# A change to a kernel

A Trainium2 kernel in Tile for eight cores. Each change is traced through the code before it is run; then its result is given, and at the end why.

## The inputs

From the reference program:

~~~python
D_MODEL = 1024
BATCH = 1
SEQ = 1024
DEPTH = 1
N_META = 16
D_CONV = D_MODEL
CONV_WIDTH = 31
N_HEADS = 8
HEAD_DIM = 128
N_KV_HEADS = 2
N_IDX_HEADS = 8
IDX_DIM = 64
TOPK_MAX = 256
D_FF = 2816
FFN_CONV_WIDTH = 3
ROPE_THETA = 10000.0
Q_BLOCK = 128
EPS = 1e-6
META_BONUS = 1e30
COLS = (
    2 * D_CONV,
    N_HEADS * HEAD_DIM,
    N_KV_HEADS * HEAD_DIM,
    N_KV_HEADS * HEAD_DIM,
    N_IDX_HEADS * IDX_DIM,
    IDX_DIM,
    N_IDX_HEADS,
    2 * D_MODEL,
)
D_IN_PROJ = sum(COLS)
kernel_name = "hybrid_conformer_dsa_gated_block"
_drawn_inputs = setup_float32
def setup_float32(seed: int = 0) -> dict:
    key = jax.random.key(0)
    ks = jax.random.split(key, 20)
    f32 = jnp.float32
    def nrm(k, shape, scale):
        return jax.random.normal(k, shape, f32) * scale
    def gain(k, shape):
        return 1.0 + 0.05 * jax.random.normal(k, shape, f32)
    return {
        "x": jax.random.normal(ks[0], (BATCH, SEQ, D_MODEL), f32),
        "meta_tokens": nrm(ks[1], (N_META, D_MODEL), 1.0),
        "mix_norm_g": gain(ks[2], (DEPTH, D_MODEL)),
        "w_in": nrm(ks[3], (DEPTH, D_MODEL, D_IN_PROJ), D_MODEL ** -0.5),
        "conv_ln_g": gain(ks[4], (DEPTH, D_CONV)),
        "conv_ln_b": nrm(ks[5], (DEPTH, D_CONV), 0.01),
        "conv_dw_w": nrm(ks[6], (DEPTH, CONV_WIDTH, D_CONV), CONV_WIDTH ** -0.5),
        "conv_dw_b": nrm(ks[7], (DEPTH, D_CONV), 0.01),
        "conv_pw_out": nrm(ks[8], (DEPTH, D_CONV, D_MODEL), D_CONV ** -0.5),
        "attn_w_o": nrm(ks[9], (DEPTH, N_HEADS * HEAD_DIM, D_MODEL), (N_HEADS * HEAD_DIM) ** -0.5),
        "w_merge_out": nrm(ks[10], (DEPTH, D_MODEL, D_MODEL), D_MODEL ** -0.5),
        "ffn_norm_g": gain(ks[11], (DEPTH, D_MODEL)),
        "ffn_up": nrm(ks[12], (DEPTH, D_MODEL, 2 * D_FF), D_MODEL ** -0.5),
        "ffn_dw_w": nrm(ks[13], (DEPTH, FFN_CONV_WIDTH, 2 * D_FF), FFN_CONV_WIDTH ** -0.5),
        "ffn_dw_b": nrm(ks[14], (DEPTH, 2 * D_FF), 0.01),
        "ffn_down": nrm(ks[15], (DEPTH, D_FF, D_MODEL), D_FF ** -0.5),
        "final_norm_g": gain(ks[16], (D_MODEL,)),
    }
def setup_float32(seed=0):
    import zlib
    import numpy as np
    out = dict(_drawn_inputs(seed))
    spreads = {}
    factors = {'conv_ln_g': 2.789, 'conv_ln_b': 8.0, 'conv_dw_b': 8.0, 'ffn_dw_b': 8.0}
    for name, (base, spread) in spreads.items():
        noise = np.random.default_rng([zlib.crc32(name.encode()), seed]).standard_normal(out[name].shape)
        drawn = base * np.exp(spread * noise) if base else spread * noise
        out[name] = __import__('jax').numpy.asarray(drawn.astype(out[name].dtype))
    for name, factor in factors.items():
        out[name] = (out[name] * factor).astype(out[name].dtype)
    return out
def setup_inputs():
    return {k: jnp.asarray(v).astype(jnp.bfloat16) for k, v in setup_float32(0).items()}
~~~

## The kernel

This version passes the check below. Parts that the changes do not touch are left out, as marked.

~~~python
import numpy as np
import ml_dtypes
from concourse.libnrt import PhysicalAddress, get_dma_mask_from_physical, logical_to_physical_core_id
from concourse import mybir
import concourse.bass as bass
AF = mybir.ActivationFunctionType
ALU = mybir.AluOpType
AX = mybir.AxisListType
F32 = mybir.dt.float32
I32 = mybir.dt.int32
BF = mybir.dt.bfloat16
GROUPS = [list(range(8))]
AXES = ("core_a", "core_b", "hbm")
D = 1024
S = 1024
NM = 16
DFF = 2816
EPS = 1e-6
NEG = -1e30
NB = 9
NW = 6
NE = 8
# ... lines 23 to 25 left out
LAG = 7
GQ = (2, 3, 4, 5)
ON_ACT = (2, 4, 5, 6)
TOPK = 256
def input_shard_spec():
    return {
        "x": (None, AXES, None),
        "conv_dw_w": (None, None, AXES),
        "conv_dw_b": (None, AXES),
    }
def _bf(a):
    return np.ascontiguousarray(np.asarray(a, np.float32).astype(ml_dtypes.bfloat16))
def _tables():
# ... lines 39 to 57 left out
    cs = []
    for half in (64, 32):
        inv = 10000.0 ** (-np.arange(half) / half)
        ang = pos[None, :] * inv[np.arange(128) % half][:, None]
        cs += [np.cos(ang), np.sin(ang)]
    t["cs"] = _bf(np.stack(cs, 1))
# ... lines 64 to 89 left out
def kernel(tc, ins, outs):
    nc = tc.nc
    T = {k: nc.inline_tensor(v, name="tab_" + k) for k, v in _tables().items()}
    w_in = ins["w_in"][0]
    def kview(w):
        return w.rearrange("(k p) c -> p k c", p=128)
    from contextlib import ExitStack
    with ExitStack() as es:
        P = es.enter_context(tc.sbuf_pool(name="pers", bufs=1))
        W = es.enter_context(tc.sbuf_pool(name="wts", bufs=NW))
        PS = es.enter_context(tc.psum_pool(name="ps", bufs=1))
        es_e = ExitStack()
        E = es_e.enter_context(tc.sbuf_pool(name="early", bufs=1))
        L = es_e.enter_context(tc.sbuf_pool(name="late", bufs=1))
        def b1(dt=F32):
            return PS.tile([128, 512 if dt == F32 else 1024], dt, tag="b1", bufs=4, name="b1")
        def b2():
            return PS.tile([128, 1024], F32, tag="b2", bufs=2, name="b2")
        KEEP = {"mats", "ft", "dwT", "gfb", "ki_all", "kv_all", "hT_all", "ga_rx", "gb_rx", "c_rx", "hb_rx",
                "sTb", "h3", "rs", "sg2", "fo", "fs", "warm", "sel", "hb_tx", "vA", "lnh", "xT", "kTm", "vm"}
        LATE = {"csq", "ls", "zc", "zT", "mb", "qT", "vb", "osb", "oT", "mix", "att", "ssq", "sT", "sg2", "rs", "lmeta",
                "qm", "ml", "m8", "mp", "mpT", "pm", "pmT"}
        def SYNC():
            return mybir.DependencyInfo(mybir.DependencyClass.Sync, mybir.DependencyReason.DATA)
        def follow(later, earlier):
            tc.add_manual_dep(later.ins, earlier.ins.name,
                              mybir.DependencyInfo(mybir.DependencyClass.NoSync, mybir.DependencyReason.DATA),
                              reason="issue order")
        def pt(shape, dt, name):
            return (P if name in KEEP else L if name in LATE else E).tile(shape, dt, name=name)
        mm = nc.tensor.matmul
        V, A, G = nc.vector, nc.scalar, nc.gpsimd
        ET = mybir.EngineType
# ... lines 123 to 127 left out
        def load(dst, src, lag=2, dep=None):
            i = nc.sync.dma_start(out=dst, in_=src)
            if len(big) >= lag:
                tc.add_manual_dep(i.ins, big[-lag].ins.name, SYNC(), reason="pace")
            if dep is not None:
                tc.add_manual_dep(i.ins, dep.ins.name, SYNC(), reason="order")
            big.append(i)
        def wtile(shape, pool=None, tag="w", bufs=None):
            t = (pool or W).tile([128, 4096], BF, tag=tag, name="w", **({"bufs": bufs} if bufs else {}))
            n = int(np.prod(shape[1:]))
            v = t[:, 0:n]
            if len(shape) == 3:
                return v.rearrange("p (a b) -> p a b", a=shape[1])
            return v.rearrange("p (a b c) -> p a b c", a=shape[1], b=shape[2])
# ... lines 142 to 149 left out
        V.memset(warm[:], 1.0)
        A.activation(warm[:, 0:1], warm[:, 1:2], AF.Abs_reciprocal_sqrt)
        w_qi = E.tile([128, 8, 584], BF, tag="bg", name="w_qi")
        nc.sync.dma_start(out=w_qi[:, :, 512:584], in_=wi[:, :, 4096:4168])
        mats = pt([128, 6, 128], BF, "mats")
        A.dma_start(out=mats[:], in_=T["mats"][:, :, :])
# ... lines 156 to 159 left out
        A.dma_start(out=cs[:, 2:4, 16:144], in_=T["cs"][:, 2:4, bass.ds(pid_a * 128 + 16, 128)])
        ft = pt([128, 64], F32, "ft")
        nc.sync.dma_start(out=w_qi[:, 0:4, 0:512], in_=wi[:, 0:4, 3584:4096])
        nc.sync.dma_start(out=w_qi[:, 4:8, 0:512], in_=wi[:, 4:8, 3584:4096])
        pid = nc.sync.partition_id()
        nc.sync.dma_start(out=ft[:], in_=T["f"][:, :])
        nc.sync.dma_start(out=cs[:, 0:2, 16:144], in_=T["cs"][:, 0:2, bass.ds(pid * 128 + 16, 128)])
        vecA = pt([32, 128], BF, "vecA")
        vecG = pt([8, 128], BF, "vecG")
        vecB = pt([128, 2, 128], BF, "vecB")
        dummy = E.tile([128, 512], BF, tag="xs", bufs=2, name="dummy")
# ... lines 171 to 173 left out
        def heat(n, first=False):
            ps = b1()
            d = dummy[:] if first else mats[:, 0:4, :].rearrange("p a b -> p (a b)")
            for _ in range(n):
                mm(ps[:], lhsT=d[:, 0:128], rhs=d, start=True, stop=True)
        def rows(v):
            return v.flatten().rearrange("(r c) -> r c", c=128)
        fw = rows(ins["ffn_dw_w"][:, :, :])
        for (dst, src) in ((vecG[:], rows(ins["mix_norm_g"][:, :])),
                           (vecA[0:8, :], rows(ins["mix_norm_g"][:, :])),
                           (vecA[8:16, :], rows(ins["ffn_norm_g"][:, :])),
# ... lines 185 to 188 left out
                           (vecB[44:88, 1, :], rows(ins["ffn_dw_b"][:, :]))):
            G.dma_start(out=dst, in_=src)
        w_kv = wtile([128, 8, 512])
        nc.sync.dma_start(out=cs[:, :, 0:16], in_=T["cs"][:, :, 0:16])
        wk4 = E.tile([128, 512], BF, tag="sg", bufs=2, name="wk4")
        V.memset(wk4[0:36, :], 0.0)
        wk4 = wk4[:].rearrange("v (g p c) -> v g p c", g=4, p=4)
        brow = E.tile([128, 512], BF, tag="sa", bufs=2, name="brow")
# ... lines 197 to 199 left out
        nc.sync.dma_start(out=brow[0:1, :].rearrange("o (g p c) -> o g p c", g=4, p=4),
                          in_=ins["conv_dw_b"][:, :].rearrange("o (g c) -> o g c", g=4).unsqueeze(2)
                          .to_broadcast([1, 4, 4, 32]))
        w_tp = pt([128, 8, 4, 128], BF, "w_tp")
        TPC = (0, 1024, 4168, 5192)
        def load_tp(i, dep=None):
            load(w_tp[:, :, i, :], wi[:, :, bass.ds(pid * 128 + TPC[i], 128)], dep=dep)
# ... lines 207 to 209 left out
        hT_all = pt([128, 8, 8, 128], BF, "hT_all")
        ga_rx = pt([128, 8, 130], BF, "ga_rx")
        gb_rx = pt([128, 8, 130], BF, "gb_rx")
        c_rx = pt([128, 8, 130], BF, "c_rx")
        hb_rx = pt([128, 9, 16], BF, "hb_rx")
        fa = hT_all[:].rearrange("p r k c -> p r (k c)")
        cc = es.enter_context(tc.collective(
            replica_groups=GROUPS,
            shared_outs=[ki_all[:], kv_all[:], hT_all[:], ga_rx[:], gb_rx[:], c_rx[:], hb_rx[:]],
            sems=11))
        incs = {}
        def send(i, dst, src, **kw):
            incs[i] = cc.remote_dma_broadcast_einops(dst, src, remote_sem=cc.sems[i], **kw)
        def recv(i, dst):
            cc.wait_inc(cc.sems[i], incs[i], acquire=[dst])
        vA = pt([128, 32], F32, "vA")
        hT = pt([128, 8, 144], BF, "hT")
        xT = pt([128, 8, 130], BF, "xT")
        ss = pt([128, 8], F32, "ss")
        junk = [E.tile([128, 1072], BF, tag="s2", bufs=4, name="junk")[:, 0:D] for _ in range(2)]
        hh = [E.tile([128, 1072], BF, tag="s2", bufs=4, name="hh")[:, 0:D] for _ in range(2)]
# ... lines 231 to 236 left out
        A.activation(junk[0][:], xo[:], AF.Square, accum_out=ss[:, 0:1])
        A.activation(ss[:, 2:3], ss[:, 0:1], AF.Abs_reciprocal_sqrt, scale=1.0 / D, bias=eps[:])
        V.tensor_scalar(hh[0][:], xo[:], ss[:, 2:3], None, ALU.mult)
        A.activation(junk[1][0:16, :], xm[:], AF.Square, accum_out=ss[0:16, 4:5])
        A.activation(ss[0:16, 6:7], ss[0:16, 4:5], AF.Abs_reciprocal_sqrt, scale=1.0 / D, bias=eps[0:16, :])
        for half in range(2):
            tp = b1(BF)
            for k in range(4):
                kk = 4 * half + k
                nc.tensor.transpose(tp[:, k * 128:k * 128 + 128], hh[0][:, kk * 128:kk * 128 + 128], ident)
            if half:
                for k in range(4):
                    A.activation(hT[:, 4 + k, 16:144], tp[:, k * 128:k * 128 + 128], AF.Identity,
                                 scale=gmix[:, 4 + k:5 + k])
            else:
                V.tensor_tensor(hT[:, 0:4, 16:144], tp[:, 0:512].rearrange("p (k n) -> p k n", k=4),
                                gmix[:, 0:4].unsqueeze(2).to_broadcast([128, 4, 128]), ALU.mult)
        hT_own = pt([128, 8, 128], BF, "hT_own")
        heat(2)
        r_last = [None]
        def rope(ps, reps, fin, split=False):
            m = reps * 128
            xs = E.tile([128, 512], BF, tag="xs", bufs=2, name="xs")
# ... lines 260 to 263 left out
            t1 = E.tile([128, 512], BF, tag="t1", bufs=2, name="t1")
            t2 = E.tile([128, 512], BF, tag="t2", bufs=3, name="t2")
            def v3(a):
                return a[:, 0:m].rearrange("p (r n) -> p r n", r=reps)
            cb = cs[:, 2, 16:144].unsqueeze(1).to_broadcast([128, reps, 128])
            sb = cs[:, 3, 16:144].unsqueeze(1).to_broadcast([128, reps, 128])
            if split:
                yield
# ... lines 272 to 275 left out
        def rope_p(ps, n, w, c0, out):
            m = n * w
            def v3(a):
                return a[:, 0:m].rearrange("p (r n) -> p r n", r=n)
# ... lines 280 to 283 left out
            t2 = E.tile([128, 512], BF, tag="t2", bufs=3, name="t2")
            A.copy(t2[:, 0:m], rp[:, 0:m])
            cb = cs[:, 0, c0:c0 + w].unsqueeze(1).to_broadcast([128, n, w])
            sb = cs[:, 1, c0:c0 + w].unsqueeze(1).to_broadcast([128, n, w])
            yield
            G.tensor_tensor(out, out, cb, ALU.mult)
# ... lines 290 to 298 left out
        r_ki = rope(ps[:, 0:128], 1,
                    lambda a, b: V.tensor_tensor(ki_own[:].unsqueeze(1), a, b, ALU.add))
        next(r_ki)
        def qfin(t0):
            def f(a, b):
                for i in range(2):
                    V.tensor_tensor(qz[64 * i:64 * i + 64, 2 * t0 + i:2 * t0 + 4:2, :], a[64 * i:64 * i + 64],
                                    b[64 * i:64 * i + 64], ALU.add)
            return f
        r_qi = []
        for t0 in (0, 2):
# ... lines 310 to 321 left out
            next(r)
            r_qi.append(r)
            if t0 == 2:
                next(r_qi[0])
# ... lines 326 to 333 left out
        def wdiag(h):
            V.tensor_scalar(dgw[:, h, :], ident, widx[:, h:h + 1], None, ALU.mult)
        dwT = pt([128, 176], F32, "dwT")
        w4 = pt([128, 4, 36], BF, "w4")
        pz = PS.tile([128, 2048], BF, tag="b2", bufs=2, name="pz")
# ... lines 339 to 350 left out
        Dg = E.tile([128, 8, 584], BF, tag="bg", name="Dg")[:].rearrange("p a b -> p (a b)")[:, 0:4 * 36 * 32]
        Dg = Dg.rearrange("p (g v c) -> p g v c", g=4, v=36)
        def build_D(g):
            G.tensor_tensor(Dg[:, g], w4[:, g, :].unsqueeze(2).to_broadcast([128, 36, 32]),
                            delta.unsqueeze(1).to_broadcast([128, 36, 32]), ALU.mult)
        cm = pt([128, 1024], BF, "cm")
        load(cm[:], T["cm"][:, bass.ds(1024 - pid * 128, 1024)], dep=ki_done)
# ... lines 358 to 361 left out
        def load_q(i):
            for k in range(2):
                load(w_q[i][:, 4 * k:4 * k + 4, :], wi[:, 4 * k:4 * k + 4, 2048 + 512 * i:2560 + 512 * i])
# ... lines 365 to 370 left out
        vis = L.tile([128, 1024], BF, tag="pe", bufs=2, name="vis")
# ... lines 372 to 378 left out
        def dots_mm(u):
            p, i = divmod(u, 2)
            for h in (2 * p, 2 * p + 1):
                b = 64 * (h % 2)
                dps[h, i] = b1()
                mm(dps[h, i][:], lhsT=qz[b:b + 64, h, :], rhs=ki_all[b:b + 64, 4 * i:4 * i + 4, :],
                   start=True, stop=True)
        def dots_ev(u):
            p, i = divmod(u, 2)
            for h in (2 * p, 2 * p + 1):
                if i == 0:
                    rr[h] = E.tile([128, 1072], BF, tag="s2", bufs=4, name="relu")[:, 0:1024]
                o = rr[h][:, 512 * i:512 * i + 512]
                if h % 2 == 0 or u % 4 == 3:
                    A.activation(o, dps[h, i][:], AF.Relu)
                else:
                    V.tensor_scalar(o, dps[h, i][:], 0.0, None, ALU.max)
        def wsum(u):
            p, i = divmod(u, 2)
            for h in (2 * p, 2 * p + 1):
                mm(acc[:, 512 * i:512 * i + 512], lhsT=dgw[:, h, :], rhs=rr[h][:, 512 * i:512 * i + 512],
                   start=h == 0, stop=h == 7)
# ... lines 401 to 405 left out
        for p in range(4):
# ... lines 407 to 410 left out
            if p == 0:
                A.activation(w4[:], pz[:, 1344:1488].rearrange("p (g v) -> p g v", g=4), AF.Copy, scale=0.5)
                for g in range(4):
                    build_D(g)
            if p == 2:
                A.activation(vis[:], cm[:], AF.Relu, scale=2e-30, bias=warm[:, 1:2])
                V.tensor_tensor(hT[:, :, 0:16], pz[:, 0:128].rearrange("p (k n) -> p k n", k=8),
                                gmix.unsqueeze(2).to_broadcast([128, 8, 16]), ALU.mult)
            if p < 3:
                dots_mm(2 * p + 2)
# ... lines 421 to 424 left out
        A.copy(vA[:], pz[:, 1280:1312])
        A.activation(lnh[:], vA[:, 16:32], AF.Copy, scale=0.5)
        A.copy(xT[:, :, 0:2], pz[:, 1536:1664].rearrange("p (k n) -> p k n", k=8)[:, :, 14:16])
        es_v.close()
# ... lines 429 to 477 left out
        sz = L.tile([128, 1024], F32, tag="lm", bufs=2, name="sz")
        jk = L.tile([128, 1024], BF, tag="pT", bufs=2, name="jk")
# ... lines 480 to 482 left out
        K = float(TOPK - NM)
# ... lines 484 to 489 left out
        V.tensor_scalar(sg_, sg_, 1e-26, None, ALU.max)
        A.activation(dd, sg_, AF.Abs_reciprocal_sqrt)
        V.tensor_tensor(sg_, sg_, dd, ALU.mult)
        wn = pt([128, 20], F32, "wn")
        V.scalar_tensor_tensor(th, kd, sg_, mu, ALU.mult, ALU.add)
        V.tensor_scalar(wn[:], ft[:, 0:20], sg_, ksum, ALU.mult, ALU.mult)
        for n in range(NB):
            V.tensor_scalar(jk[:], sc[:], th, 0.0, ALU.is_ge, ALU.add, accum_out=cnt)
# ... lines 498 to 506 left out
        V.max(out=v8[:], in_=sz[:])
# ... lines 508 to 512 left out
        Xp = E.tile([128, 1072], BF, tag="s2", bufs=4, name="Xp")[:].rearrange("p (g t) -> p g t", g=4)
        G.memset(Xp[:, :, 0:8], 0.0)
        def tp_mm(i, blk):
            ps = b1()
            if blk < 2:
                for k in range(8):
                    mm(ps[:], lhsT=w_tp[:, k, i, :], rhs=hT_all[:, 4 * blk:4 * blk + 4, k, :], start=k == 0, stop=k == 7)
                return ps
            for k in range(8):
                mm(ps[:, 0:16], lhsT=w_tp[:, k, i, :], rhs=hT[:, k, 0:16], start=k == 0, stop=k == 7)
            return ps
        for blk in (2, 0, 1):
            n = 512 if blk < 2 else 16
            c0 = 16 + 512 * blk if blk < 2 else 0
            pg = tp_mm(1, blk)
            sg = E.tile([128, 512], BF, tag="sg", bufs=2, name="sg")
            A.activation(sg[:, 0:n], pg[:, 0:n], AF.Tanh, scale=0.5)
            if blk == 1:
                next(pend[6])
                next(pend[6])
            pa = tp_mm(0, blk)
            sa = E.tile([128, 512], BF, tag="sa", bufs=2, name="sa")
            A.copy(sa[:, 0:n], pa[:, 0:n])
            A.activation(sg[:, 0:n], sg[:, 0:n], AF.Copy, bias=1.0)
            G.tensor_tensor(hc[:, c0:c0 + n], sa[:, 0:n], sg[:, 0:n], ALU.mult)
            if blk == 0:
                for h0 in (0, 2, 4, 6):
# ... lines 540 to 542 left out
        def shift_in(g, p, eng):
            (A.copy if eng is A else eng.tensor_copy)(
                Xp[32 * p:32 * p + 32, g, 8:268],
                hc[32 * g:32 * g + 32, :].rearrange("c (t p) -> c p t", p=4)[:, p, :])
# ... lines 547 to 549 left out
        def load2(w):
            r = []
            for i in range(2):
                t = wtile([128, 8, 512])
                for k in range(2):
                    load(t[:, 4 * k:4 * k + 4, :], kview(w)[:, 4 * k:4 * k + 4, 512 * i:512 * i + 512])
                r.append(t)
            return r
        w_pw = load2(ins["conv_pw_out"][0])
# ... lines 559 to 567 left out
        def special():
            ps = b1()
            for h in range(8):
                mm(ps[:, 16 * h:16 * h + 16], lhsT=qT[:, h, 2:130], rhs=kTm[:, h // 4, :], start=True, stop=True)
            A.activation(lmeta[:], ps[:, 0:128].rearrange("p (h m) -> p h m", h=8), AF.Copy, scale=-c_s)
            V.tensor_reduce(mmax, lmeta[:], AX.X, ALU.min)
            qm = pt([128, 16], BF, "qm")
# ... lines 575 to 580 left out
            V.tensor_tensor(ml[:], ps[0:8, 0:32].rearrange("p (g m) -> p g m", g=2),
                            ft[0:8, 32:64].rearrange("p (g m) -> p g m", g=2), ALU.add)
            m8 = pt([8, 4], F32, "m8")
            V.tensor_reduce(m8[:, 0:2], ml[:], AX.X, ALU.max)
            V.tensor_tensor(ml[:], ml[:], m8[:, 0:2].unsqueeze(2).to_broadcast([8, 2, 16]), ALU.subtract)
            A.activation(ml[:], ml[:], AF.Exp, scale=c_s)
            yield
            V.tensor_reduce(m8[:, 2:4], ml[:], AX.X, ALU.add)
            V.reciprocal(m8[:, 2:4], m8[:, 2:4])
            mp = pt([8, 2, 16], BF, "mp")
            V.tensor_tensor(mp[:], ml[:], m8[:, 2:4].unsqueeze(2).to_broadcast([8, 2, 16]), ALU.mult)
            yield
            tp = b1(BF)
# ... lines 594 to 604 left out
        csq = L.tile([128, 8, 130], BF, tag="sq", name="csq")
        ls = pt([128, 4, 130], F32, "ls")
        lb = pt([128, 2, 130], BF, "lb")
        zc = L.tile([128, 8, 130], BF, tag="zo", name="zc")
        zT = pt([128, 8, 130], BF, "zT")
        def ln_sq():
            return G.tensor_tensor(csq[:, 0:4, :], c_rx[:, 0:4, :], c_rx[:, 0:4, :], ALU.mult)
        def ln_stats():
            st = b1()
            for k in range(8):
                mm(st[:, 0:130], lhsT=ones, rhs=c_rx[:, k, :], start=k == 0, stop=k == 7)
            for k in range(8):
                mm(st[:, 256:386], lhsT=ones, rhs=csq[:, k, :], start=k == 0, stop=k == 7)
            A.activation(ls[:, 0, :], st[:, 0:130], AF.Copy, scale=1.0 / D)
            A.activation(ls[:, 2, :], st[:, 256:386], AF.Copy, scale=1.0 / D)
        def ln_var():
            V.tensor_tensor(ls[:, 1, :], ls[:, 0, :], ls[:, 0, :], ALU.mult)
            V.tensor_tensor(ls[:, 1, :], ls[:, 2, :], ls[:, 1, :], ALU.subtract)
            V.tensor_scalar(ls[:, 1, :], ls[:, 1, :], 0.0, EPS, ALU.max, ALU.add)
        def ln_rs():
            v, y, t = ls[:, 1, :], ls[:, 3, :], ls[:, 2, :]
            V.tensor_scalar(y.bitcast(I32), v.bitcast(I32), 1, None, ALU.arith_shift_right)
            V.tensor_scalar(y.bitcast(I32), y.bitcast(I32), -1.0, 1597463007.0, ALU.mult, ALU.add)
            for _ in range(2):
                G.tensor_tensor(t, y, y, ALU.mult)
                G.tensor_tensor(t, t, v, ALU.mult)
                G.tensor_scalar(t, t, -0.5, 1.5, ALU.mult, ALU.add)
                i = G.tensor_tensor(y, y, t, ALU.mult)
            return i
        def ln_sub():
            G.tensor_tensor(zc[:], c_rx[:], ls[:, 0, :].unsqueeze(1).to_broadcast([128, 8, 130]), ALU.subtract)
        def ln_apply():
            ln_half(G, 1)
        def ln_half(eng, i):
            eng.tensor_tensor(zc[:, 4 * i:4 * i + 4, :], zc[:, 4 * i:4 * i + 4, :],
                              ls[:, 3, :].unsqueeze(1).to_broadcast([128, 4, 130]), ALU.mult)
        def ln_affine(k0, k1):
            for k in range(k0, k1):
                V.tensor_scalar(zc[:, k, :], zc[:, k, :], lnh[:, k:k + 1], lnh[:, 8 + k:9 + k], ALU.mult, ALU.add)
        def ln_tanh(i):
            A.activation(zT[:, 4 * i:4 * i + 4, :], zc[:, 4 * i:4 * i + 4, :], AF.Tanh)
        def ln_sum(i):
            V.scalar_tensor_tensor(zT[:, 4 * i:4 * i + 4, :], zT[:, 4 * i:4 * i + 4, :], 1.0,
                                   zc[:, 4 * i:4 * i + 4, :], ALU.add, ALU.mult)
        c_tx = pt([128, 8, 130], BF, "c_tx")
        def window(src, c0, w):
            v = src[:, c0:c0 + 1]
            return bass.AP(tensor=v.tensor, offset=v.offset, ap=[list(v.ap[0]), [32, 8], [1, w]])
        def shift_out(g, r, src, eng):
            q = 3 - r
            n = 33 if q >= 2 else 32
            c0 = 3 if q >= 2 else 4
            d0 = q - 2 if q >= 2 else q + 2
            (A.copy if eng is A else eng.tensor_copy)(
                c_tx[32 * g:32 * g + 32, :, d0:d0 + 4 * n - 3:4], window(src[32 * r:32 * r + 32, :], c0, n))
        g_tx = [pt([128, 8, 130], BF, "g_tx%d" % i) for i in range(2)]
        def gate(i, blk):
            pg = tp_mm(2 + i, blk)
            if blk < 2:
                A.activation(g_tx[i][:, 4 * blk:4 * blk + 4, 2:130],
                             pg[:].rearrange("p (r n) -> p r n", r=4), AF.Tanh, scale=0.5)
            else:
                A.activation(g_tx[i][:, :, 0:2], pg[:, 14:16].unsqueeze(1).to_broadcast([128, 8, 2]), AF.Tanh,
                             scale=0.5)
        def gate_q(q):
            ps = b1()
            for k in range(8):
                mm(ps[:, 0:256], lhsT=w_tp[:, k, 3, :], rhs=hT_all[:, 2 * q:2 * q + 2, k, :], start=k == 0, stop=k == 7)
            A.activation(g_tx[1][:, 2 * q:2 * q + 2, 2:130], ps[:, 0:256].rearrange("p (r n) -> p r n", r=2),
                         AF.Tanh, scale=0.5)
        for blk in (2, 0, 1):
            gate(0, blk)
        send(3, ga_rx[:], g_tx[0][:], rearrange="R p S c -> S p R c")
        def conv(g):
            ps = b1()
            mm(ps[:, 0:260], lhsT=brow[0:1, 128 * g:128 * g + 128], rhs=ones[0:1, 0:1].to_broadcast([1, 260]),
               start=True, stop=False)
            for t in range(9):
                mm(ps[:, 0:260], lhsT=Dg[:, g, 32 - 4 * t:36 - 4 * t, :].rearrange("p v c -> p (v c)"),
                   rhs=Xp[:, g, 8 - t:268 - t], start=False, stop=t == 8)
            if g != 1:
                for r in range(4):
                    shift_out(g, r, ps, V if g == 2 else A)
            else:
                cev = E.tile([128, 512], BF, tag="t1", bufs=2, name="cev")
                A.copy(cev[:, 0:260], ps[:, 0:260])
                for r in range(4):
                    shift_out(g, r, cev, G)
        def proj_T(w, rhs, fn, groups=((0, 3), (3, 3), (6, 2))):
            for (n0, n) in groups:
                ps = b1()
                for k in range(8):
                    for i in range(n):
                        c = n0 + i
                        mm(ps[:, 130 * i:130 * i + 130], lhsT=w[c // 4][:, k, (c % 4) * 128:(c % 4) * 128 + 128],
                           rhs=rhs[:, k, :], start=k == 0 and i == 0, stop=k == 7, skip_group_check=True)
                fn(n0, n, ps[:, 0:130 * n].rearrange("p (r n) -> p r n", r=n))
                yield
        mix = pt([128, 8, 130], BF, "mix")
        osb = L.tile([128, 8, 130], BF, tag="sq", name="osb")
        O = {}
        lps, pes, pTs, lms = {}, {}, {}, {}
        def logits(h):
            lp = lps[h] = b2()
            for i in range(2):
                mm(lp[:, 512 * i:512 * i + 512], lhsT=qT[:, h, 2:130],
                   rhs=kv_all[:, 4 * i:4 * i + 4, 128 * (h // 4):128 * (h // 4) + 128], start=True, stop=True)
        def ttr(h):
            lm = lms[h] = L.tile([128, 1024], F32, tag="lm", bufs=2, name="lm")
            V.tensor_tensor_reduce(lm[:], lps[h][:], mb[:], -c_s, mmax[:, h:h + 1], ALU.add, ALU.min, mxx[:, h:h + 1])
        def expo(h):
            pe = pes[h] = L.tile([128, 1024], BF, tag="pe", bufs=2, name="pe")
            A.activation(pe[:], lms[h][:], AF.Exp, bias=mxx[:, h:h + 1], scale=-1.0, accum_out=ssum[:, h:h + 1])
        def flip(h):
            tp = b1(BF)
            for k in range(8):
                nc.tensor.transpose(tp[:, 128 * k:128 * k + 128], pes[h][:, 128 * k:128 * k + 128], ident)
            pTs[h] = L.tile([128, 1024], BF, tag="pT", bufs=2, name="pT")
            (A.copy if h in ON_ACT else V.tensor_copy)(pTs[h][:], tp[:])
        def av(h):
            g = h // 4
            if g not in O:
                O[g] = b1()
            for k in range(8):
                mm(O[g][:, 128 * (h % 4):128 * (h % 4) + 128], lhsT=pTs[h][:, 128 * k:128 * k + 128],
                   rhs=kv_all[:, k, 256 + 128 * g:384 + 128 * g],
                   start=(k == 0 and h % 4 == 0), stop=False, skip_group_check=True)
        pm = pt([128, 8, 16], BF, "pm")
        pmT = pt([64, 2, 128], BF, "pmT")
        def fin_a(g):
            h0, h1 = 4 * g, 4 * g + 4
            V.tensor_tensor(lmeta[:, h0:h1, :], lmeta[:, h0:h1, :],
                            mxx[:, h0:h1].unsqueeze(2).to_broadcast([128, 4, 16]), ALU.subtract)
            A.activation(pm[:, h0:h1, :], lmeta[:, h0:h1, :], AF.Exp, scale=-1.0)
        def fin_a2(g):
            h0, h1 = 4 * g, 4 * g + 4
            V.tensor_reduce(msum[:, h0:h1], pm[:, h0:h1, :], AX.X, ALU.add)
            V.tensor_tensor(msum[:, h0:h1], msum[:, h0:h1], ssum[:, h0:h1], ALU.add)
            V.reciprocal(rinv[:, h0:h1], msum[:, h0:h1])
        def fin_b(g):
            tp = b1(BF)
            nc.tensor.transpose(tp[0:64, 0:128], pm[:, 4 * g:4 * g + 4, :].rearrange("p h m -> p (h m)"), ident)
            V.tensor_copy(pmT[:, g, :], tp[0:64, 0:128])
        def fin_c(g):
            mm(O[g][:], lhsT=pmT[:, g, :], rhs=vb[:, 4 * g:4 * g + 4, :], start=False, stop=True, skip_group_check=True)
            V.tensor_tensor(osb[:, 4 * g:4 * g + 4, 0:128], O[g][:].rearrange("p (h d) -> p h d", h=4),
                            rinv[:, 4 * g:4 * g + 4].unsqueeze(2).to_broadcast([128, 4, 128]), ALU.mult)
        def fin_d(g):
            tp = b1(BF)
            for h in range(4):
                nc.tensor.transpose(tp[:, 128 * h:128 * h + 128], osb[:, 4 * g + h, 0:128], ident)
            V.tensor_copy(oT[:, 4 * g:4 * g + 4, 2:130], tp[:, 0:512].rearrange("p (h n) -> p h n", h=4))
        es_m.close()
        es_m.enter_context(tc.manual_schedule(engines={ET.PE, ET.SP, ET.Pool, ET.Activation, ET.DVE}))
        recv(1, kv_all[:])
        next(spc)
        conv(0)
        logits(0)
        ttr(0)
        expo(0)
        logits(1)
        ttr(1)
        next(spc)
        conv(1)
        expo(1)
        conv(2)
        logits(2)
        next(spc)
        conv(3)
        ttr(2)
        for g in range(2):
            G.tensor_tensor(vb[:, 4 * g:4 * g + 4, :],
                            vx[:, 128 * g:128 * g + 128].unsqueeze(1).to_broadcast([64, 4, 128]),
                            ft[0:64, 20:24].unsqueeze(2).to_broadcast([64, 4, 128]), ALU.mult)
        send(4, c_rx[:], c_tx[:], rearrange="R p S c -> S p R c")
        recv(3, ga_rx[:])
        recv(4, c_rx[:])
        pwg = proj_T(w_pw, zT, lambda n0, n, ps: V.scalar_tensor_tensor(
            mix[:, n0:n0 + n, :], ga_rx[:, n0:n0 + n, :], 1.0, ps, ALU.add, ALU.mult))
        for h in range(8):
            if 0 < h < 6:
                logits(h + 2)
                ttr(h + 2)
            flip(h)
            if h < 6:
                expo(h + 2)
            if h == 0:
                gate(1, 2)
                ln_done = ln_sq()
            if h in GQ:
                gate_q(h - GQ[0])
            if h == GQ[3]:
                send(8, gb_rx[:], g_tx[1][:], rearrange="R p S c -> S p R c")
            if h == 2:
                V.tensor_tensor(csq[:, 4:8, :], c_rx[:, 4:8, :], c_rx[:, 4:8, :], ALU.mult)
                ln_stats()
                ln_sub()
            if h == 3:
                ln_var()
                ln_rs()
                ln_apply()
            if h:
                av(h - 1)
            if 3 <= h <= 4:
                next(spc)
            if h == 3:
                fin_a(0)
            if h == 4:
                fin_a2(0)
                fin_b(0)
            if h == 5:
                ln_half(V, 0)
                ln_affine(0, 4)
                fin_c(0)
            if h == 6:
                ln_tanh(0)
                fin_a(1)
                ln_affine(4, 8)
            if h == 7:
                ln_tanh(1)
                ln_sum(0)
                ln_sum(1)
                fin_d(0)
        av(7)
        next(pwg)
        recv(8, gb_rx[:])
        fin_a2(1)
        rwarm = A.activation(warm[:, 0:1], rinv[:, 7:8], AF.Abs_reciprocal_sqrt)
        fin_b(1)
        next(pwg)
        fin_c(1)
        next(pwg)
        fin_d(1)
        def mixb(n0, n, ps):
            t = L.tile([128, 3, 130], BF, tag="mb3", bufs=2, name="mb3")
            V.scalar_tensor_tensor(t[:, 0:n, :], gb_rx[:, n0:n0 + n, :], 1.0, ps, ALU.add, ALU.mult)
            V.tensor_tensor(mix[:, n0:n0 + n, :], mix[:, n0:n0 + n, :], t[:, 0:n, :], ALU.add)
        for _ in proj_T(w_o, oT, mixb):
            pass
        sT = pt([128, 8, 130], F32, "sT")
        sTb = pt([128, 8, 130], BF, "sTb")
        ssq = L.tile([128, 8, 130], BF, tag="sq", name="ssq")
        rs = pt([128, 2, 130], F32, "rs")
        pid_g = nc.gpsimd.partition_id()
        sg2 = pt([128, 8, 130], BF, "sg2")
        hb_tx = pt([128, 16], BF, "hb_tx")
        hb_ev = []
        def resid(n0, n, ps):
            V.scalar_tensor_tensor(sT[:, n0:n0 + n, :], ps, 0.5, xT[:, n0:n0 + n, :], ALU.mult, ALU.add)
            if n0 + n == 8:
                for dst, c0 in ((hb_tx[:], 128), (hb_rx[:, 0, :], 0)):
                    hb_ev.append(V.tensor_copy(dst.rearrange("p (k c) -> p k c", k=8), sT[:, :, c0:c0 + 2]))
                send(5, hb_rx[:, 1:9, :], hb_tx[:], repeat="R p e -> S p R e")
            A.activation(ssq[:, n0:n0 + n, :], sT[:, n0:n0 + n, :], AF.Square)
            G.tensor_copy(sTb[:, n0:n0 + n, :], sT[:, n0:n0 + n, :])
            V.tensor_tensor(sg2[:, n0:n0 + n, :], sT[:, n0:n0 + n, :],
                            gffn[:, n0:n0 + n].unsqueeze(2).to_broadcast([128, n, 130]), ALU.mult)
        for _ in proj_T(w_mg, mix, resid, ((0, 3), (3, 3), (6, 1), (7, 1))):
            pass
        st = b1()
        for k in range(8):
            mm(st[:, 0:130], lhsT=ones, rhs=ssq[:, k, :], start=k == 0, stop=k == 7)
        A.activation(rs[:, 1, :], st[:, 0:130], AF.Abs_reciprocal_sqrt, scale=1.0 / D, bias=ft[:, 28:29])
        h3 = pt([128, 8, 130], BF, "h3")
        hb_done = hb_ev[0]
        for i in range(2):
            V.tensor_tensor(h3[:, 4 * i:4 * i + 4, 2:130], sg2[:, 4 * i:4 * i + 4, 2:130],
                            rs[:, 1, 2:130].unsqueeze(1).to_broadcast([128, 4, 128]), ALU.mult)
        V.tensor_copy(rs[:, 0, 2:130], rs[:, 1, 2:130])
        recv(5, hb_rx[:])
        es_e.close()
        FP = es.enter_context(tc.sbuf_pool(name="ffn", bufs=1, reuse_waits="tile"))
        K2 = FP
        up = kview(ins["ffn_up"][0])
        dn = ins["ffn_down"][0].rearrange("(t p) c -> p t c", p=128)
        wu, wd = {}, {}
        def fslot(shape, i):
            if i < NE or i >= NE + NW:
                return wtile(shape, FP, "f%d" % i, 1)
            return wtile(shape)
        slot = 0
        for c in range(11):
            wu[c] = fslot([128, 8, 2, 256], slot)
            slot += 1
            for i in range(2):
                load(wu[c][:, :, i, :], up[:, :, i * DFF + 256 * c:i * DFF + 256 * c + 256],
                     lag=3 if slot > NE + 1 else 2, dep=ln_done if c == 0 else hb_done if (slot, i) == (NE + 1, 0) else None)
            if c % 2 == 0:
                n = min(2, 11 - c)
                w = fslot([128, 2 * n, D], slot)
                slot += 1
                for q in range(n):
                    load(w[:, 2 * q:2 * q + 2, :], dn[:, 2 * (c + q):2 * (c + q) + 2, :], lag=3 if slot > NE + 1 else 2)
                for q in range(n):
                    wd[c + q] = w[:, 2 * q:2 * q + 2, :]
        es_m.close()
        es.enter_context(tc.manual_schedule(engines={ET.PE, ET.SP, ET.Pool, ET.Activation, ET.DVE}))
        F = [b2() for _ in range(2)]
        def fmm(k):
            mm(F[k // 4][:, 128 * (k % 4):128 * (k % 4) + 128], lhsT=sTb[:, k, 2:130], rhs=ident, start=k % 4 == 0,
               stop=False, skip_group_check=True)
        for k in range(6):
            fmm(k)
        dwv = dwT[:].rearrange("p (j t) -> p j t", j=4)
        ups, ys, gg = {}, {}, {}
        def up_mm(u, c0, c1, src, half=(0, 1)):
            c, j = divmod(u, 2)
            if u not in ups:
                ups[u] = b1()
            for i in half:
                for k in range(8):
                    mm(ups[u][:, 130 * i + c0:130 * i + c1], lhsT=wu[c][:, k, i, 128 * j:128 * j + 128],
                       rhs=src[:, k, c0:c1], start=k == 0, stop=k == 7)
        def evac(u):
            ps = ups[u]
            y = ys[u] = [K2.tile([128, 128], F32, tag="y%d" % i, bufs=4, name="y%d" % i) for i in range(2)]
            for i in range(2):
                t = 22 * i + u
                b = 130 * i
                A.activation(y[i][:], ps[:, b + 2:b + 130], AF.Identity, scale=dwv[:, 2, t:t + 1],
                             bias=dwv[:, 3, t:t + 1])
            for o in (1, 0):
                for i in range(2):
                    t = 22 * i + u
                    b = 130 * i + o
                    V.scalar_tensor_tensor(y[i][:], ps[:, b:b + 128], dwv[:, o, t:t + 1], y[i][:], ALU.mult, ALU.add)
        def glu(u, eng):
            y = ys[u]
            A.activation(y[0][:], y[0][:], AF.Silu)
            gg[u] = K2.tile([128, 128], BF, tag="gg", bufs=8, name="gg")
            eng.tensor_tensor(gg[u][:], y[0][:], y[1][:], ALU.mult)
        def down(u, half=(0, 1)):
            c, j = divmod(u, 2)
            for i in half:
                mm(F[i][:, 0:512], lhsT=gg[u][:], rhs=wd[c][:, j, 512 * i:512 * i + 512],
                   start=False, stop=u == 21, skip_group_check=True)
        up_mm(0, 2, 130, sg2)
        fmm(6)
        fmm(7)
        hs = K2.tile([128, 8, 2], BF, tag="hs", name="hs")
        hq = K2.tile([128, 8, 2], BF, tag="hq", name="hq")
        G.tensor_copy(hs[:], hb_rx[:, bass.ds(pid_g, 1), :].rearrange("p o (k c) -> p (o k) c", k=8))
        A.activation(hq[:], hs[:], AF.Square)
        G.tensor_tensor(sg2[:, :, 0:2], hs[:], gffn.unsqueeze(2).to_broadcast([128, 8, 2]), ALU.mult)
        up_mm(1, 2, 130, sg2, (0,))
        hst = b1()
        for k in range(8):
            mm(hst[:, 0:2], lhsT=ones, rhs=hq[:, k, :], start=k == 0, stop=k == 7)
        A.activation(rs[:, 0, 0:2], hst[:, 0:2], AF.Abs_reciprocal_sqrt, scale=1.0 / D, bias=ft[:, 28:29])
        G.tensor_tensor(h3[:, :, 0:2], sg2[:, :, 0:2], rs[:, 0, 0:2].unsqueeze(1).to_broadcast([128, 8, 2]), ALU.mult)
        A.activation(warm[:, 1:2], rs[:, 0, 0:1], AF.Silu)
        up_mm(1, 0, 130, sg2, (1,))
        up_mm(1, 0, 2, sg2, (0,))
        up_mm(0, 0, 2, sg2)
        for u in range(2):
            raw = K2.tile([128, 2, 130], F32, tag="raw", bufs=2, name="raw")
            V.tensor_tensor(raw[:], ups[u][:, 0:260].rearrange("p (i n) -> p i n", i=2),
                            rs[:, 0, :].unsqueeze(1).to_broadcast([128, 2, 130]), ALU.mult)
            ups[u] = raw[:].rearrange("p i n -> p (i n)")
        order = [0, 2, 3, 1] + list(range(4, 22))
        for u in range(22):
            if u >= 4:
                up_mm(u, 0, 130, h3)
            if u == 1:
                up_mm(2, 0, 130, h3)
            if u == 2:
                up_mm(3, 0, 130, h3)
            evac(order[u])
            if u >= 1:
                glu(order[u - 1], G)
            if u >= LAG:
                down(order[u - LAG])
        glu(21, V)
        fs = pt([128, 4], F32, "fs")
        A.activation(warm[:, 0:1], ft[:, 28:29], AF.Abs_reciprocal_sqrt)
        for u in range(22 - LAG, 21):
            down(u, (0,))
        for u in range(22 - LAG, 20):
            down(u, (1,))
        down(21, (0,))
        down(20, (1,))
        down(21, (1,))
        junk = K2.tile([128, 512], BF, tag="junk", name="junk")
        A.activation(junk[:], F[0][:, 0:512], AF.Square, accum_out=fs[:, 0:1])
        fg = K2.tile([128, 512], BF, tag="fg", name="fg")
        V.tensor_scalar(fs[:, 2:3], fs[:, 0:1], 1.0 / D, ft[:, 28:29], ALU.mult, ALU.add)
        V.tensor_tensor(fg[:], F[0][:, 0:512], gfb[:, 0:512], ALU.mult)
        A.activation(junk[:], F[1][:, 0:512], AF.Square, accum_out=fs[:, 1:2])
        A.activation(fs[:, 3:4], fs[:, 1:2], AF.Abs_reciprocal_sqrt, scale=1.0 / D, bias=fs[:, 2:3])
        fo = pt([128, D], BF, "fo")
        ov = outs[0][0].rearrange("(r p) c -> p r c", p=128)
        cols = [(256 * i, 256 * i + 256) for i in range(4)]
        fsem = [cc.sems[i] for i in (6, 7, 9, 10)]
        for c0, c1 in cols:
            if c0 < 512:
                V.tensor_scalar(fo[:, c0:c1], fg[:, c0:c1], fs[:, 3:4], None, ALU.mult)
            else:
                V.scalar_tensor_tensor(fo[:, c0:c1], F[c0 // 512][:, c0 % 512:c0 % 512 + c1 - c0], fs[:, 3:4], gfb[:, c0:c1], ALU.mult, ALU.mult)
            (nc.sync, nc.scalar)[c0 // 256 % 2].dma_start(out=ov[:, 0, c0:c1], in_=fo[:, c0:c1])
        for arm in tc.SwitchCoreId([ET.Pool]):
            rank = arm.logical % 8
            chip = arm.logical - rank
            node = arm.node_id_4
            def phys(k):
                return logical_to_physical_core_id(chip + k, node)
            dst = PhysicalAddress.from_phys(phys(0), node_id=node)
            for i, (c0, c1) in enumerate(cols if rank else []):
                cc.remote_dma(fa[:, rank, c0:c1], fo[:, c0:c1], remote_sem=fsem[i], pid=dst.pnc,
                              routing_id=dst.rid,
                              dma_engine_mask=get_dma_mask_from_physical(phys(rank), phys(0)))
            if rank == 0:
                got = sum(get_dma_mask_from_physical(phys(k), phys(0)).bit_count() for k in range(1, 8))
                for i, (c0, c1) in enumerate(cols):
                    cc.wait_inc(fsem[i], got, acquire=[fa[:, 1:8, c0:c1]])
        for i, (c0, c1) in enumerate(cols):
            (nc.sync, nc.scalar)[i % 2].dma_start(out=ov[:, 1:8, c0:c1], in_=fa[:, 1:8, c0:c1])
~~~

## The check

Each version is built for the chip and then run in the instruction-level simulator with its race detector on. The run must end, and the outputs must be finite and agree with the reference within bounds. A version can fail by a data race, a semaphore race, a deadlock, NaN or inf, wrong values, a read of memory that it has not written, or a refusal by the build. The simulator fills memory that was never written with NaN and refuses most reads of bytes that still belong to an earlier tile. Tile gives a tile its slot at its first write; tiles of one tag take their slots in the order in which the code first writes them, while other ready work may be reordered; a deadlock over slots is found when the kernel is built. The race detector takes semaphore waits and drains, with what follows from them, as order. Queue order serves between TensorE's matmuls and transposes, except in the row-tile case below; on another engine it does not order a compute instruction's write after an earlier compute instruction's read, whatever the distance. It also counts as data races, when nothing orders them, two engines on one PSUM bank and 32-partition quadrant, reads included; two matmuls from different row tiles of one tiling mode into one bank and quadrant; and two Pool instructions in which different Q7 cores both read or both write the same 16 partitions, the cores being counted from each operand's start partition. A wait on an engine's compute instruction covers its earlier compute instructions. Most reads of SBUF or PSUM bytes last written under another tensor's name are refused, padding included.

## Change 1, to the kernel above

~~~diff
--- before.py
+++ after.py
@@ -849,11 +849,12 @@
         sg2 = pt([128, 8, 130], BF, "sg2")
         hb_tx = pt([128, 16], BF, "hb_tx")
         hb_ev = []
+        def hb_copy(dst, c0):
+            hb_ev.append(V.tensor_copy(dst.rearrange("p (k c) -> p k c", k=8), sT[:, :, c0:c0 + 2]))
         def resid(n0, n, ps):
             V.scalar_tensor_tensor(sT[:, n0:n0 + n, :], ps, 0.5, xT[:, n0:n0 + n, :], ALU.mult, ALU.add)
             if n0 + n == 8:
-                for dst, c0 in ((hb_tx[:], 128), (hb_rx[:, 0, :], 0)):
-                    hb_ev.append(V.tensor_copy(dst.rearrange("p (k c) -> p k c", k=8), sT[:, :, c0:c0 + 2]))
+                hb_copy(hb_tx[:], 128)
                 send(5, hb_rx[:, 1:9, :], hb_tx[:], repeat="R p e -> S p R e")
             A.activation(ssq[:, n0:n0 + n, :], sT[:, n0:n0 + n, :], AF.Square)
             G.tensor_copy(sTb[:, n0:n0 + n, :], sT[:, n0:n0 + n, :])
@@ -861,16 +862,14 @@
                             gffn[:, n0:n0 + n].unsqueeze(2).to_broadcast([128, n, 130]), ALU.mult)
         for _ in proj_T(w_mg, mix, resid, ((0, 3), (3, 3), (6, 1), (7, 1))):
             pass
+        hb_copy(hb_rx[:, 0, :], 0)
         st = b1()
-        for k in range(8):
+        def st_mm(k):
             mm(st[:, 0:130], lhsT=ones, rhs=ssq[:, k, :], start=k == 0, stop=k == 7)
-        A.activation(rs[:, 1, :], st[:, 0:130], AF.Abs_reciprocal_sqrt, scale=1.0 / D, bias=ft[:, 28:29])
+        for k in range(7):
+            st_mm(k)
         h3 = pt([128, 8, 130], BF, "h3")
         hb_done = hb_ev[0]
-        for i in range(2):
-            V.tensor_tensor(h3[:, 4 * i:4 * i + 4, 2:130], sg2[:, 4 * i:4 * i + 4, 2:130],
-                            rs[:, 1, 2:130].unsqueeze(1).to_broadcast([128, 4, 128]), ALU.mult)
-        V.tensor_copy(rs[:, 0, 2:130], rs[:, 1, 2:130])
         recv(5, hb_rx[:])
         es_e.close()
         FP = es.enter_context(tc.sbuf_pool(name="ffn", bufs=1, reuse_waits="tile"))
@@ -907,12 +906,12 @@
             fmm(k)
         dwv = dwT[:].rearrange("p (j t) -> p j t", j=4)
         ups, ys, gg = {}, {}, {}
-        def up_mm(u, c0, c1, src, half=(0, 1)):
+        def up_mm(u, c0, c1, src, half=(0, 1), ks=range(8)):
             c, j = divmod(u, 2)
             if u not in ups:
                 ups[u] = b1()
             for i in half:
-                for k in range(8):
+                for k in ks:
                     mm(ups[u][:, 130 * i + c0:130 * i + c1], lhsT=wu[c][:, k, i, 128 * j:128 * j + 128],
                        rhs=src[:, k, c0:c1], start=k == 0, stop=k == 7)
         def evac(u):
@@ -938,7 +937,15 @@
             for i in half:
                 mm(F[i][:, 0:512], lhsT=gg[u][:], rhs=wd[c][:, j, 512 * i:512 * i + 512],
                    start=False, stop=u == 21, skip_group_check=True)
-        up_mm(0, 2, 130, sg2)
+        up_mm(0, 2, 130, sg2, (0,), range(7))
+        st_mm(7)
+        A.activation(rs[:, 1, :], st[:, 0:130], AF.Abs_reciprocal_sqrt, scale=1.0 / D, bias=ft[:, 28:29])
+        for i in range(2):
+            V.tensor_tensor(h3[:, 4 * i:4 * i + 4, 2:130], sg2[:, 4 * i:4 * i + 4, 2:130],
+                            rs[:, 1, 2:130].unsqueeze(1).to_broadcast([128, 4, 128]), ALU.mult)
+        V.tensor_copy(rs[:, 0, 2:130], rs[:, 1, 2:130])
+        up_mm(0, 2, 130, sg2, (0,), (7,))
+        up_mm(0, 2, 130, sg2, (1,))
         fmm(6)
         fmm(7)
         hs = K2.tile([128, 8, 2], BF, tag="hs", name="hs")
~~~

### Trace

1. The hunks, in order.
 - `hb_copy` becomes a helper. Only the `hb_tx` copy stays in `resid`, before `send(5, ...)`.
 - `hb_copy(hb_rx[:, 0, :], 0)` moves after the `proj_T(w_mg, ...)` loop and still precedes `recv(5, ...)`.
 - The `st` sum is split: k = 0..6 stay, and k = 7 becomes a later `st_mm(7)`.
 - The `rs[:, 1, :]` activation, the two `h3` products and the `rs[:, 0, 2:130]` copy move past `es_e.close()`, past the weight loads and past `es_m.close()`.
 - `up_mm` gains `ks`.
 - `up_mm(0, ...)` is cut into half 0 with k 0..6, half 0 with k 7, then half 1, with `st_mm(7)` and the moved block after the first piece.

2. Halo copies. `hb_ev[0]` is still the `hb_tx` copy, made at n0 = 7, n = 1, so `hb_done` names the same instruction. `send(5, ...)` reads `hb_tx` after that write and targets rows 1:9 of `hb_rx`. The moved copy writes row 0 from `sT[:, :, 0:2]`. `sT` comes from pool L (it is in LATE, not KEEP), and L is still open there. Can a peer write row 0? The destination `hb_rx[:, 1:9, :]` says no. `recv(5, hb_rx[:])` follows, and the dynamic read `hb_rx[:, bass.ds(pid_g, 1), :]` depends on the copy as well. This closes.

3. PSUM group of `st`. It is a one-bank `b1` tile. k = 0 has start, k = 1..6 accumulate, and k = 7 comes later with stop. Does anything clear its bits in between? The `fmm` matmuls write the two `b2` tiles F, and `up_mm(0, ...)` writes `ups[0]`, a different `b1` tile. The Trainium skill on PSUM says a first matmul clears only its own bank in the quadrants it writes, so the partial sum survives.

4. `b1` slots, bufs = 4. First writes from here run `st`, `ups[0]`, `ups[1]`, `hst`: four live tiles. The fifth is `ups[2]`, written at u = 1, after the `rs[:, 1, :]` activation has read `st`. Does `ups[0]` wait on a tile whose reader is now later? It takes the slot of an older projection tile, read by `resid` already. No cycle arises.

5. The group inside `ups[0]`. Half 0, columns 2:130: k = 0 starts, k = 1..6 add. After `st_mm(7)` in another bank, k = 7 adds. Half 1, columns 132:260, then starts at k = 0 and clears the bank's bits while half 0 is complete and only its data matters. Later `up_mm(0, 0, 2, sg2)` writes columns 0:2 and 130:132 with its own start. No sum is interrupted, and the values agree with the earlier order.

6. Names of the moved operands. `rs`, `h3`, `sg2`, `ft` and `sTb` are in KEEP, so `pt` places them in P. `mats` (behind `ones` and `ident`) is also KEEP. All of them outlive `es_e.close()`. `st` is in PS. VectorE and ScalarE operands are unchanged, so legality is unchanged.

7. The remaining operand of `st_mm(7)` is `ssq[:, k, :]`, made by `ssq = L.tile([128, 8, 130], BF, tag="sq", name="ssq")`. L was entered on `es_e`: `L = es_e.enter_context(...)`. After `es_e.close()` the pool is gone. Before the change all eight reads of `ssq` stood before the close; now one stands after it. Does KEEP rescue it? No: `ssq` does not go through `pt` and is not listed there.

8. What takes those bytes? `FP` is opened immediately after the close. Its 17 slots run 0..16; indices 0..7 and 14..16 are in FP, each 4096 × 2 = 8192 bytes, so 11 × 8 = 88 KiB per partition. `y` adds 4 KiB, `gg` 2 KiB, `raw` about 2 KiB. This roughly 96 KiB needs the room that E and L gave up, since P, W (6 × 8 = 48 KiB) and the scratch remain. `ssq` is 2080 bytes in the released region. The exact overlay cannot be formed from the printed lines, but a large cover of E plus L is plain.

9. Is a new writer ordered behind `st_mm(7)`? The FP loads are traced before `st_mm(7)`. With `reuse_waits="tile"` a load waits for the accessors of the old tile it covers; those known at the close are the ScalarE squares and `st_mm(0)` to `st_mm(6)`. The printed dependencies (`ln_done`, `hb_done`, pacing among the loads) do not name `st_mm(7)`. So the read lies outside the lifetime its pool gives, and a weight load may own the bytes.

10. Could the late read instead be counted in the release? Then a load covering `ssq` waits for `st_mm(7)`, which stands on TensorE behind `up_mm(0, 2, 130, sg2, (0,), range(7))`, which needs `wu[0]`. If slot f0 covered `ssq`, that would be a cycle. E is opened before L, so f0 more likely covers E, and in that reading the kernel could run. The printed lines do not settle this.

11. Other readers after the close: `fmm` reads `sTb` and `up_mm` reads `sg2`, both in P, and `hs` reads `hb_rx`, in KEEP. `ssq` is the only name read past its pool.

12. Weighing. Arithmetic, PSUM groups, the halo exchange and tag rotation hold. The one fault is the read of `ssq[:, 7, :]` after `es_e.close()`. The likeliest outcome is a refused read of released bytes that belong to another tile; an unordered weight load over the same bytes is the near alternative. A pass remains possible if the late access extends the tile's life.

Verdict before the run: it reads memory that it has not written, or goes out of bounds (chance of passing: 27 in 100).

### Result

The version deadlocked.

~~~text
concourse.bass_interp.DeadlockException: Deadlock detected!
Core 0, ins I-1542, BassTilePoolBoundary (release boundary of pool late) from kernel.py::874 deadlocked waiting for instruction I-1616, InstMatmult from kernel.py::868 to complete in instruction I-1542
Core 0, ins I-1542, BassTilePoolBoundary (release boundary of pool late) from kernel.py::874 deadlocked waiting for instruction I-4640, BassTileRelease from test.py::544 to start in instruction I-1542
Core 0, ins I-1544, BassTilePoolBoundary (alloc boundary of pool ffn) from kernel.py::875 deadlocked waiting for instruction I-1542, BassTilePoolBoundary (release boundary of pool late) from kernel.py::874 to start in instruction I-1544
Core 0, ins I-1548, InstDMACopy from kernel.py::129 deadlocked waiting for instruction I-1544, BassTilePoolBoundary (alloc boundary of pool ffn) from kernel.py::875 to complete in instruction I-1548
Core 0, ins I-1549, InstDMACopy from kernel.py::129 deadlocked waiting for instruction I-1544, BassTilePoolBoundary (alloc boundary of pool ffn) from kernel.py::875 to complete in instruction I-1549
Core 0, ins I-1549, InstDMACopy from kernel.py::129 deadlocked waiting for instruction I-1548, InstDMACopy from kernel.py::129 to start in instruction I-1549
Core 0, ins I-1551, InstDMACopy from kernel.py::129 deadlocked waiting for instruction I-1548, InstDMACopy from kernel.py::129 to complete in instruction I-1551
Core 0, ins I-1551, InstDMACopy from kernel.py::129 deadlocked waiting for instruction 
~~~

## Trying a fix

Steps 7 and 10 found it. I-1542 (`late` release, 874) awaits I-1616, the line-868 matmul in `st_mm(7)`; I-1544 and load I-1548 wait behind. The message is cut. Squares need storage outliving L: `h3` is persistent and idle until `st` is read, costing no space.

~~~diff
--- before.py
+++ after.py
@@ -844,5 +844,5 @@
         sT = pt([128, 8, 130], F32, "sT")
         sTb = pt([128, 8, 130], BF, "sTb")
-        ssq = L.tile([128, 8, 130], BF, tag="sq", name="ssq")
+        ssq = h3 = pt([128, 8, 130], BF, "h3")
         rs = pt([128, 2, 130], F32, "rs")
         pid_g = nc.gpsimd.partition_id()
@@ -869,5 +869,4 @@
         for k in range(7):
             st_mm(k)
-        h3 = pt([128, 8, 130], BF, "h3")
         hb_done = hb_ev[0]
         recv(5, hb_rx[:])
~~~

The late matmul now reads a tile of P, so the release of `late` needs nothing behind the weight loads. Shape, dtype and pool total stay as they were. The new risk is overwriting squares with `h3` products: these need `rs`, which needs the completed `st`, and Tile orders the rewrite. A second fault could still show in the moved `hb_rx` copy or the PSUM group held open, but both look sound. Chance of passing: 86 in 100.

The patched version passed the check.

The run confirms that squares kept in `h3` remove the deadlock; the patched version was not run on a chip. It cures the fault and gives up none of the change's order: each `h3` product already needs an `rs` value computed after the `st` sum. The moved `hb_rx` copy and the split groups passed with it, but no run tested either alone. No other printed read needs the same mend.

## Why change 1 failed

The deciding rule shows in the message: a pool's release boundary waits also for an access to its tile written after the close, and the next pool's alloc boundary waits here for that release. TensorE, in manual order, reaches `st_mm(7)` only after `up_mm(0, ...)` has read `wu[0]`, a tile of the next pool. The printed message is cut before this last link, which is read from the order of the code. Before the change all eight `st` matmuls preceded every reader of `wu[0]`.

On a chip. The build stops while the instructions are being ordered, so no program exists and nothing reaches a chip.

The trace in hindsight. Step 10 held the cycle and let it go. It made the deadlock depend on whether "slot f0 covered `ssq`" and dismissed it because "E is opened before L, so f0 more likely covers E". That E is opened before L is printed; that the overlay decides, and where f0 lies, were assumed. The boundaries belong to the pools, and the message has the loads wait for that of "ffn", so the place of f0 inside the pool did not decide.

Step 9 assumed that only the accessors "known at the close" count, and step 7 that "the pool is gone" at that point. A tile's release depends on all its accessors, so the refused read ranked first in step 12 had no basis. Step 12 also took an extended life of the tile for a way to pass, when that extension is what deadlocks. Step 9 read `reuse_waits="tile"` as a wait only for the covered tile, but the message has the loads wait for the alloc boundary of "ffn".

With the boundary rule, the printed order shows it: `es_e.close()`, FP opened, the loads of `wu[0]`, `up_mm(0, ...)` under a manual schedule that includes `ET.PE`, then `st_mm(7)` on `ssq` from `L.tile`.

The patched version has no read of a tile of L past the close, since `ssq` is then the tile `h3` in P. The counts of 17 slots, 11 of them in FP, and 88 KiB are right.

To carry over. When a read is moved past the close of its tile's pool, list what must run before it, both in its engine's manual order and through its operands. If any of that needs a tile of a pool whose alloc boundary waits for that close, the two wait on each other, whichever bytes the new tile takes.
